# A change to a kernel

A Trainium2 kernel in raw Bass. Each change is traced through the code before it is run; then its result is given, and at the end why.

## The inputs

From the reference program:

~~~python
D_MODEL = 1024
BATCH = 1
SEQ = 128
DEPTH = 2
DEC_BATCH = 1
DEC_SEQ = 512
PAST_LEN = 128
GRID_W = 64
CHUNK = 128
EPS = 1e-6
GMLP_GROUPS = 4
GMLP_W = 256
CONV_W = 256
CONV_K = 31
RET_HEADS = 4
RET_DK = 64
RET_DV = 64
RET_W = RET_HEADS * RET_DV
MLA_HEADS = 4
MLA_Q_LORA = 192
MLA_KV_LORA = 128
MLA_NOPE = 64
MLA_ROPE = 32
MLA_V = 64
MLA_W = MLA_HEADS * MLA_V
MIX_W = GMLP_W + CONV_W + RET_W + MLA_W
ROPE_THETA = 10000.0
N_EXPERTS = 16
EXPERT_FF = 1024
EC_CAPACITY = 2
IN_SIZES = (GMLP_W, GMLP_W, CONV_W, CONV_W, RET_HEADS * RET_DK, RET_HEADS * RET_DK, RET_W, RET_W, RET_W, MLA_Q_LORA, MLA_KV_LORA, MLA_ROPE)
IN_W = sum(IN_SIZES)
F32 = jnp.float32
kernel_name = 'hybrid_prefix_diffusion_trunk'
~~~

The reference program's inputs, by name, type and shape:

~~~text
x_prompt: float32 [1, 128, 1024]
x_sample: float32 [1, 512, 1024]
cache_mla_ckv: float32 [1, 2, 128, 128]
cache_mla_kpe: float32 [1, 2, 128, 32]
state_ret: float32 [1, 2, 2, 4, 64, 64]
c: float32 [1, 1024]
c_ctx: float32 [1024]
w_mod: float32 [2, 1024, 6144]
b_mod: float32 [2, 6144]
norm1_g: float32 [2, 1024]
w_in: float32 [2, 1024, 2656]
sg_norm_g: float32 [2, 256]
sg_w: float32 [2, 4, 128, 128]
sg_b: float32 [2, 4, 128]
conv_w: float32 [2, 31, 256]
conv_b: float32 [2, 256]
conv_ln_g: float32 [2, 256]
conv_ln_b: float32 [2, 256]
conv_pw: float32 [2, 256, 256]
ret_decay_f: float32 [2, 4]
ret_decay_b: float32 [2, 4]
ret_gn_g: float32 [2, 256]
q_norm_g: float32 [2, 192]
w_uq: float32 [2, 192, 384]
kv_norm_g: float32 [2, 128]
w_ukv: float32 [2, 128, 512]
w_out: float32 [2, 1024, 1024]
norm2_g: float32 [2, 1024]
router: float32 [2, 1024, 16]
w_gate: float32 [2, 16, 1024, 1024]
w_up: float32 [2, 16, 1024, 1024]
w_down: float32 [2, 16, 1024, 1024]
final_norm_g: float32 [1024]
~~~

## The kernel

This version passes the check below. Parts that the changes do not touch are left out, as marked.

~~~python
from contextlib import ExitStack
import concourse.bass as bass
from concourse import mybir
import numpy as np
F32 = mybir.dt.float32
U32 = mybir.dt.uint32
ALU = mybir.AluOpType
ACT = mybir.ActivationFunctionType
AX = mybir.AxisListType
P = 128
D = 1024
KD = D // P
DEPTH = 2
TS, TP = 4, 1
NT = TS + TP
CTX = TS
# ... lines 17 to 21 left out
NG = GW // P
# ... lines 23 to 27 left out
QL, KL, ROPE, NOPE, QK = 192, 128, 32, 64, 96
MLA_IN = QL + KL + ROPE
EXPERTS, FF = 16, 1024
# ... lines 31 to 34 left out
STRIP = 32
SLOTS = CAPS + STRIP
GROWS = CAPS + CAPP
# ... lines 38 to 76 left out
PARTS = 4
HELD = (0, 1, 2, 5)
HELD_UNITS = [PARTS * g + i for g in HELD for i in range(PARTS - 1)]
# ... lines 80 to 86 left out
def mod_job(u):
    if u // PARTS not in HELD:
        return f"mod.{u}"
    return f"group.{u // PARTS}" if u % PARTS == PARTS - 1 else None
TOKEN_MAJOR = ("vg", "rv", "rgf", "rgb")
W_JOBS, T_JOBS, N_JOBS = [], [], []
for _s in STEPS:
# ... lines 94 to 99 left out
    elif _k == "norm1":
        W_JOBS += [f"{_k}.w{i}" for i in range(2)]
        T_JOBS += [f"{_k}.{i}" for i in range(4, KD + 2)]
    elif _k == "in":
        W_JOBS += ["mla_a.s", "mla_a.p", "mla_b"] if _a == "mla" else [f"{_a}.s", f"{_a}.p"] if _a in TOKEN_MAJOR else [f"{_a}.0", f"{_a}.1"]
        T_JOBS += ["ktok.0", "ktok.1", "ktok.p"] if _a == "rk" else []
    elif _k == "latents":
        T_JOBS += ["cq.0", "cq.1", "cq.p", "ckv.0", "ckv.1", "kpe.0", "kpe.1"]
    elif _k == "mla_q":
        W_JOBS += ["q.0", "q.1", "q.2"]
        T_JOBS += [f"qh.{h}" for h in range(HEADS)] + ["qh.p"]
# ... lines 111 to 124 left out
        W_JOBS += ["g1.s", "g1.p"]
    elif _k == "retention":
        N_JOBS += [f"kv.{t}" for t in range(NT)]
        N_JOBS += [f"rs.{_t}.{_h}" for _t in range(NT) for _h in range(2)]
        T_JOBS += [f"ro.{_t}.{_h}" for _t in range(NT) for _h in range(2)]
# ... lines 130 to 137 stand in the diff
    elif _k == "choose":
        T_JOBS += ["afft.s"]
    elif _k == "tables":
        T_JOBS += ["tables"]
    elif _k == "rows_g2":
        W_JOBS += ["g2.s", "g2.p"]
    if _k in ("att", "att_end"):
        for _i in [int(_a)] if _k == "att" else range(NBLOCK, ATT_STEPS):
            if weighed_at(_i) is not None:
                N_JOBS += [f"pv.{weighed_at(_i)}"]
            if turned_at(_i) is not None:
                T_JOBS += [f"pt.{turned_at(_i)}"] + ([f"pt.{turned_at(_i)}b"] if turned_at(_i) < NBLOCK - 1 else [])
for _jobs in (W_JOBS, T_JOBS, N_JOBS):
    if len(_jobs) % 2:
        _jobs.append("spare")
OUT_TILES = (CTX, *range(TS))
# ... lines 154 to 156 left out
T_EXPERT = 2
POOL_TILES = 3
COMBINED = EXPERTS * T_EXPERT
T_MOE = COMBINED + COMBINE
LAST = EXPERTS - 1
# ... lines 162 to 172 stand in the diff
        out[name] = (at, at + n)
        at += n
    return out, at
PAT, NPARAM = spans(PARAMS)
NGAIN = PAT["bmod"][1]
CAT, NCONST = spans(CONSTS)
NSMALL = 432
KEPT = PAT["router"][1]
START = 1
class Jobs:
    def __init__(self, jobs, moe, per_expert, done, out, ahead=0):
        self.at = {j: i for i, j in enumerate(jobs)}
        self.dense, self.layer, self.expert, self.done_sem, self.out_sem = len(jobs), len(jobs) + moe, per_expert, done, out
        self.ahead = ahead
        assert len(self.at) == len(jobs) and self.layer % 2 == 0 and per_expert % 2 == 0 and ahead % 2 == 0
    def index(self, job):
        return self.at[job] if isinstance(job, str) else self.dense + job
    def buf(self, job):
        return self.index(job) % 2
    def full(self, l, job, e=0):
        return l * self.layer + e * self.expert + self.index(job) + self.ahead
    def half(self, l, job, e=0):
        return l * (self.layer // 2) + e * (self.expert // 2) + self.index(job) // 2 + self.ahead // 2
    def claim(self, pe, l, job, e=0):
        pe.wait_ge(self.out_sem[self.buf(job)], START + self.half(l, job, e))
    def finish(self, ins):
        ins.then_inc(self.done_sem, 1)
    def wait(self, eng, l, job, e=0):
        eng.wait_ge(self.done_sem, START + self.full(l, job, e) + 1)
    def take(self, ins, job):
        ins.then_inc(self.out_sem[self.buf(job)], 1)
    def taken(self, eng, l, job, e=0):
        eng.wait_ge(self.out_sem[self.buf(job)], START + self.half(l, job, e) + 1)
# ... lines 206 to 217 left out
    def start_layer(self, l, before=0):
# ... lines 219 to 223 left out
    def wait(self, n):
        self.eng.wait_ge(self.sem, self.base + n)
# ... lines 226 to 231 left out
def build(nc, io):
    ctx = ExitStack()
    with ctx:
# ... lines 235 to 238 left out
        def carve(region, at, *dims, parts=(0, P)):
            n = int(np.prod(dims))
            v = region[parts[0]:parts[1], at:at + n]
            names = " ".join(f"d{i}" for i in range(len(dims)))
            return v.rearrange(f"p ({names}) -> p {names}", **{f"d{i}": d for i, d in enumerate(dims)}) if len(dims) > 1 else v
# ... lines 244 to 251 left out
        RING = 12
        ring_r = sb("ring", RING * 2 * D)
# ... lines 254 to 256 left out
        def par(name, *dims, parts=(0, P)):
            return carve(par_r, PAT[name][0], *(dims or (PARAMS[name],)), parts=parts)
        def con(name, *dims, parts=(0, P)):
            return carve(con_r, CAT[name][0], *(dims or (CONSTS[name],)), parts=parts)
# ... lines 261 to 268 left out
        A2 = carve(sb("scale2", KD * 2), 0, KD, 2)
        small_r = sb("stats", NSMALL)
        _at = [0]
        def small(*dims):
            v = carve(small_r, _at[0], *dims)
            _at[0] += int(np.prod(dims))
# ... lines 275 to 290 left out
        def room(n):
            r_at[0] += n
            assert r_at[0] <= RING * 2 * D
            return r_at[0] - n
        MLA0 = room(max(NT * MLA_IN, 3 * NTOK))
        mla = carve(ring_r, MLA0, NT, MLA_IN)
        prob = carve(ring_r, MLA0, 3, NTOK)
        LAT0 = room(HEADS * NTOK + HEADS * NKEY + 6 * GW + NKEY)
        qhT = carve(ring_r, LAT0, HEADS, NTOK, parts=(0, QK))
        khT = carve(ring_r, LAT0 + HEADS * NTOK, HEADS, NKEY)
        vall = carve(ring_r, LAT0 + HEADS * (NTOK + NKEY), 6, GW)
        ckvT = carve(ring_r, LAT0 + HEADS * (NTOK + NKEY) + 6 * GW, NKEY)
        kdk = carve(ring_r, LAT0, 2, NT, GW)
        otok = carve(ring_r, LAT0 + 2 * NT * GW, NT, 2 * GW)
        osq = carve(ring_r, LAT0 + 4 * NT * GW, NT, 2 * GW)
        QT0 = room(NG * NTOK)
        cqT = carve(ring_r, QT0, NG, NTOK)
        qT = carve(ring_r, QT0, NG, NTOK)
        UV0 = room(2 * NG * NTOK)
        uT = carve(ring_r, UV0, NG, NTOK)
        vg = carve(ring_r, UV0 + NG * NTOK, NT, GW)
        probT = carve(ring_r, UV0, 4, NTOK)
        sm = carve(ring_r, UV0, 2, 2, 2 * GW)
        GL0 = room(NG * CROW)
        glu = carve(ring_r, GL0, NG, CROW)
        csq = carve(ring_r, GL0, NG, NTOK)
        CA0 = room(NG * CVAL)
        cacc = carve(ring_r, CA0, NG, CVAL)
        zT = carve(ring_r, CA0, NG, NTOK)
        kvs = carve(ring_r, CA0, NT, 2, NG * NOPE)
        lat_sq = carve(ring_r, UV0, NT, QL + KL)
        rot_k = carve(ring_r, UV0 + NT * (QL + KL), TS, ROPE)
        rot_q = carve(ring_r, UV0, TS, HEADS, ROPE)
        CS0 = room(NG * NTOK)
        cscr = carve(ring_r, CS0, NG, NTOK)
        qdec = carve(ring_r, CS0, 2, NG, P)
        yct = carve(ring_r, CS0, NT, GW)
        KT0 = room(2 * NG * NTOK)
        kT = carve(ring_r, KT0, NG, NTOK)
        ktok = carve(ring_r, KT0 + NG * NTOK, NT, GW)
        qtok = carve(ring_r, KT0, NT, HEADS * QK)
        RV0 = room(3 * NT * GW)
        rv = carve(ring_r, RV0, NT, GW)
        gates = carve(ring_r, RV0 + NT * GW, 2, NT, GW)
        g1b = carve(h_r, 0, 2, D)
        qTd = carve(h_r, 2 * D, 2, NG, SAMPLE)
        otmp = carve(h_r, 2 * D, 2, HALFW)
        sret = carve(h_r, 2 * D + 2 * NG * SAMPLE, TS, 2, NG, NOPE)
# ... lines 339 to 346 stand in the diff
        def moe(*dims, parts=(0, P)):
            at = moe_at[0]
            moe_at[0] += int(np.prod(dims))
            assert moe_at[0] <= KD * NTOK
            return carve(h_r, at, *dims, parts=parts)
# ... lines 352 to 365 left out
        rows = xn_r[0:GROWS, 0:D]
        last_places, last_con = moe(2), moe(PROMPT)
        token_no = xn_r[:, CTX * D:CTX * D + SAMPLE]
        last_lat = xn_r[:, CTX * D + SAMPLE:CTX * D + 2 * SAMPLE]
        rows_h = nc.dram_tensor("moe_rows", (NTOK, D), F32, kind="Internal").ap()
        sums_h = nc.dram_tensor("moe_sums", (NTOK + DUMMY, D), F32, kind="Internal").ap()
# ... lines 372 to 375 left out
        T = Jobs(T_JOBS, T_MOE, T_EXPERT, sem("turned_done"), [sem("turned_out0"), sem("turned_out1")])
        N = Jobs(N_JOBS, 0, 0, sem("narrow_done"), [sem("narrow_out0"), sem("narrow_out1")])
# ... lines 378 to 404 left out
        s_out_half, s_out3, s_routed, s_tile_lg = sem("out_half_done"), sem("out3_landed"), sem("router_scaled"), sem("tile_logits_done")
# ... lines 406 to 417 left out
        def bank(R, job, rows=P):
            return {id(W): psW, id(T): psT, id(N): psN}[id(R)][0:rows, R.buf(job), :]
# ... lines 420 to 439 left out
        def _(sp):
# ... lines 441 to 497 left out
            def layer(l, more):
# ... lines 499 to 515 left out
                N.wait(sp, l, "lg.s")
# ... lines 517 to 555 left out
            sp.dma_start(stream_r[:, 0:D], io["final_g"].partition_broadcast(P)).then_inc(s_fg, 16)
# ... lines 557 to 562 left out
        def _(pe):
            mm = nc.tensor.matmul
# ... lines 565 to 655 left out
            def latents(l):
# ... lines 657 to 663 left out
                rows = [ctxt[:, t, :] for t in range(TS)] + [cache, ctxt[:, CTX, :]]
# ... lines 665 to 830 left out
            def retention(l):
# ... lines 832 to 834 left out
                for t in range(NT):
# ... lines 836 to 838 left out
                    for d in dirs:
                        for c in range(NG):
                            for half in range(2):
                                h = 2 * c + half
                                at = (d * NG + c) * 64
                                ins = mm(o[half * 64:half * 64 + 64, at:at + 64], kdk[:, d, t, h * 64:(h + 1) * 64], rv[:, t, h * 64:(h + 1) * 64], start=True, stop=True)
                    N.finish(ins)
                def ret_scores(t):
                    for half in range(2):
                        N.claim(pe, l, f"rs.{t}.{half}")
                    for c in range(NG):
                        for half in range(2):
                            p = slice(half * 64, half * 64 + 64)
                            ins = mm(bank(N, f"rs.{t}.{half}")[:, c * P:(c + 1) * P], kT[p, c, t * P:(t + 1) * P], qT[p, c, t * P:(t + 1) * P], start=True, stop=True)
                            if c == NG - 1:
                                N.finish(ins)
                def ret_cross(t):
# ... lines 856 to 858 left out
                    for half in range(2):
                        T.claim(pe, l, f"ro.{t}.{half}")
                    if t == CTX:
                        return
                    for d in range(2):
                        for c in range(NG):
                            for half in range(2):
                                p = slice(half * 64, half * 64 + 64)
                                first = t == (0 if d == 0 else TS - 1)
                                st = par("s0", 2, NG, NOPE)[p, d, c, :] if first else sret[p, t, d, c, :]
                                mm(bank(T, f"ro.{t}.{half}")[:, (d * NG + c) * 64:(d * NG + c + 1) * 64], qTd[p, d, c, t * P:(t + 1) * P], st,
                                   start=(d == 0 and c == 0), stop=False)
                def ret_inner(t):
                    for half in range(2):
                        N.taken(pe, l, f"rs.{t}.{half}")
                    for half in range(2):
                        for d in range(2):
                            for c in range(NG):
                                h = 2 * c + half
                                ins = mm(bank(T, f"ro.{t}.{half}")[:, (d * NG + c) * 64:(d * NG + c + 1) * 64], sm[:, t % 2, d, half * GW + c * P:half * GW + (c + 1) * P],
                                         rv[:, t, h * 64:(h + 1) * 64], start=(t == CTX and d == 0 and c == 0), stop=(d == 1 and c == NG - 1))
                        T.finish(ins)
# ... lines 881 to 888 left out
                for t in range(NT):
                    if t < NSTREAM:
                        if t == 0:
                            W.claim(pe, l, f"o.{CTX}")
# ... lines 893 to 897 left out
                W.claim(pe, l, "o.0")
# ... lines 899 to 906 left out
            def out_part(l, t, u, chunks):
                for k in chunks:
                    ins = mm(bank(W, f"o.{t}")[:, u * GW:(u + 1) * GW], yT[:, k, t * P:(t + 1) * P], out_weights[u][:, k, :],
                             start=(u % 2 == 0 and k == OTHERS[0]), stop=(u % 2 == 1 and k == RET_CHUNKS[-1]))
                return ins
            def out_turn(l, i, half):
                t = OUT_TILES[i]
                pe.wait_ge(s_res, 2 * (l * NT + i) + half + 1)
                o = bank(T, f"xt.{t}.{half}")
                transposes(l, f"xt.{t}.{half}", [(o[:, j * P:(j + 1) * P], x[:, t, (4 * half + j) * P:(4 * half + j + 1) * P]) for j in range(4)])
            def tile_logits(l, i):
                t = OUT_TILES[i]
# ... lines 919 to 932 stand in the diff
                    ins.then_inc(s_tile_lg, 1)
            def out_proj(l):
                for j in ("yc.1", "yc.p"):
                    T.taken(pe, l, j)
                for i, t in enumerate(OUT_TILES):
                    chunks = RET_CHUNKS if i < 2 else ALL
                    if i >= 2:
# ... lines 940 to 945 stand in the diff
                    out_part(l, t, 2, chunks)
                    if i == 0:
                        pe.wait_ge(s_out3, 16 * l + 16)
                    if i == NT - 1:
                        out_turn(l, i, 0)
                    W.finish(out_part(l, t, 3, ALL))
                    if i:
                        tile_logits(l, i - 1)
# ... lines 954 to 962 stand in the diff
                    ins = mm(bank(N, "bias.r", 2)[:, 0:EXPERTS], modT[:, 3 * KD + k, :], rt[:, k, 0:EXPERTS], start=(k == 0), stop=(k == KD - 1))
                N.finish(ins)
                N.taken(pe, l, "bias.r")
                N.claim(pe, l, "bias")
                for s_ in range(2):
                    ins = mm(bank(N, "bias")[:, s_ * EXPERTS:(s_ + 1) * EXPERTS], ident[0:2, s_:s_ + 1].broadcast_to([2, P]), bias_rows[0:2, :], start=True, stop=True)
                N.finish(ins)
            def choose(l, which):
                pe.wait_ge(s_aff, 2 * l + (2 if which == "s" else 1))
                o = bank(T, f"afft.{which}", EXPERTS)
                tiles = range(TS) if which == "s" else [CTX]
                transposes(l, f"afft.{which}", [(o[:, n * P:(n + 1) * P], aff[:, t, :]) for n, t in enumerate(tiles)])
            def turn_tables(l):
                pe.wait_ge(s_chosen, l + 1)
                T.claim(pe, l, "tables")
# ... lines 978 to 983 left out
                T.finish(ins)
            def rows_g2(l):
                N.taken(pe, l, "modc.5")
                W.claim(pe, l, "g2.s")
                o = bank(W, "g2.s")
                for k in range(KD):
                    ins = nc.tensor.transpose(o[:, k * P:(k + 1) * P], modT[:, 5 * KD + k, 1:2].broadcast_to([P, P]), ident)
                W.finish(ins)
                W.claim(pe, l, "g2.p")
                o = bank(W, "g2.p")
                for j in range(QW // P):
                    for q in range(4):
                        col = modT[:, 5 * KD + q * (QW // P) + j, 0:1].broadcast_to([P, STRIP])
                        ins = mm(o[q * STRIP:(q + 1) * STRIP, j * P:(j + 1) * P], col, ident, start=True, stop=True)
                W.finish(ins)
            def turn_rows_in(l, e, ahead):
                pe.wait_ge(s_rows, (l * EXPERTS + e + ahead) * 16 + 16)
                for i in range(T_EXPERT):
                    job = ahead * T_EXPERT + i
                    T.claim(pe, l, job, e)
                    if i == 0:
                        settle(pe)
                    for k in range(4):
                        ins = nc.tensor.transpose(bank(T, job)[:, k * GROWS:(k + 1) * GROWS], rows[:, (4 * i + k) * P:(4 * i + k + 1) * P], ident[0:GROWS, 0:GROWS])
                    T.finish(ins)
            def latent_gate_up(m):
                for k in range(KD):
                    pe.wait_ge(s_slot[k], (m + 1) * 32)
                    for w in range(2):
                        for h in range(2):
                            ins = mm(psW[h * 64:(h + 1) * 64, 0, w * HALFW:(w + 1) * HALFW], xT[:, k, 0:CAPS], ring[:, k, w, h * HALFW:(h + 1) * HALFW], start=(k == 0), stop=(k == KD - 1))
                ins.then_inc(s_lat_up, 1)
            def context_gate_up(m):
                for k in range(KD):
                    for w in range(2):
                        for q in range(4):
                            ins = mm(psW[q * STRIP:(q + 1) * STRIP, 1, w * QW:(w + 1) * QW], xT[:, k, CAPS:SLOTS],
# ... lines 1021 to 1073 left out
            def combine_latent(l, tiles):
                for t in tiles:
                    for c in range(2):
# ... lines 1077 to 1084 left out
                        mm(psW[:, 0, c * HALFW:(c + 1) * HALFW], sel, ye[p, :], start=True, stop=True).then_inc(s_odd_summed, 1)
# ... lines 1086 to 1184 left out
        def _(act):
# ... lines 1186 to 1189 left out
            def norm_std(n):
                act.wait_ge(s_ss, n + 1)
                A(std, ss, ACT.Sqrt, scale=1.0 / D, bias=con("eps")).then_inc(s_std, 1)
# ... lines 1193 to 1245 left out
            def decays(l):
                A(lgt[:, 0, :], par("dec"), ACT.Exp, scale=float(np.log(2.0))).then_inc(s_dexp, 1)
                act.wait_ge(s_dec, l + 1)
                A(lgt[:, 4, :], lgt[:, 1, :], ACT.Ln).then_inc(s_dlog, 1)
            def ret_tables(l):
                act.wait_ge(s_lg, l + 1)
                lg = lgt[:, 5, :]
# ... lines 1253 to 1295 left out
            for l in range(DEPTH):
                for s in STEPS:
# ... lines 1298 to 1307 left out
                    elif kind == "in":
# ... lines 1309 to 1329 left out
                        elif arg == "vg":
                            rows_out(l, "vg", vg)
                            act.wait_ge(s_vss, l + 1)
                            A(vstd, vss, ACT.Sqrt, scale=1.0 / GW, bias=con("eps")).then_inc(s_vstd, 1)
# ... lines 1334 to 1337 left out
                        if arg == "mla":
                            act.wait_ge(s_mss, l + 1)
                            A(mstd[:, 0, :], mss[:, 0, :], ACT.Sqrt, scale=1.0 / QL, bias=con("eps"))
                            A(mstd[:, 1, :], mss[:, 1, :], ACT.Sqrt, scale=1.0 / KL, bias=con("eps")).then_inc(s_mstd, 1)
                    elif kind == "latents":
                        act.wait_ge(s_lat, l + 1)
                        act.dma_start(io["new_ckv"][0, bass.ds(l, 1)].rearrange("l p n -> (l p) n"), ctxt[:, CTX, 0:KL]).then_inc(s_ctx_out, 16)
                        act.dma_start(io["new_kpe"][0, bass.ds(l, 1)].rearrange("l p n -> (l p) n"), ctxt[:, CTX, KL:KL + ROPE]).then_inc(s_ctx_out, 16)
# ... lines 1346 to 1373 left out
                    elif kind == "conv_var":
                        out(N, l, "var", cstd, bank(N, "var")[:, 0:NT], ACT.Sqrt, bias=con("eps"))
                        W.taken(act, l, "cstd")
                        for c in range(NG):
                            A(zT[:, c, :], cscr[:, c, :], ACT.Silu, scale=par("lng")[:, c:c + 1], bias=par("lnb")[:, c:c + 1]).then_inc(s_z, 1)
# ... lines 1379 to 1389 left out
                    elif kind == "rows_g1":
                        for s_, job in ((1, "g1.s"), (0, "g1.p")):
                            out(W, l, job, g1b[:, s_, :], bank(W, job))
                    elif kind == "retention":
# ... lines 1394 to 1401 left out
                        def ret_std(t):
                            act.wait_ge(s_ovar, l * NT + t + 1)
                            A(rdev[:, t, :], rvar[:, t, :], ACT.Sqrt, scale=1.0 / NOPE, bias=con("eps")).then_inc(s_ostd, 1)
# ... lines 1405 to 1421 left out
                        turned_rows_out(l, "yc", 2 * NG, par("gng"))
# ... lines 1423 to 1425 left out
                    elif kind == "out":
                        def square(i, half):
                            t = OUT_TILES[i]
                            act.wait_ge(s_res, 2 * (l * NT + i) + half + 1)
                            c = slice(half * HALFW, (half + 1) * HALFW)
# ... lines 1431 to 1440 stand in the diff
                            A(std[:, tiles], ss[:, tiles], ACT.Sqrt, scale=1.0 / D, bias=con("eps")).then_inc(s_std2, 1)
                            act.wait_ge(s_centred, n + 1)
                            A(aff[:, tiles], aff[:, tiles], ACT.Exp).then_inc(s_lexp, 1)
                        for i, t in enumerate(OUT_TILES):
                            if i:
                                x_out(i - 1)
                            for half in range(2):
                                if 2 * i + half:
                                    act.wait_ge(s_unit_sq, 2 * (l * NT + i) + half)
                                square(i, half)
                                if i == NT - 1 and half == 0:
# ... lines 1452 to 1458 stand in the diff
                        act.dma_start(sums_h[t * P:(t + 1) * P], x[:, t, :]).then_inc(s_x_kept, 16)
                        act.wait_ge(s_rstd2, 2 * l + 2)
                        for t in range(NT):
                            A(xn[:, t, :], x[:, t, :], ACT.Identity, scale=rstd[:, t:t + 1]).then_inc(s_rows_ready, 1)
                        act.wait_ge(s_rows_ready, NT * l + NT)
                        settle(act)
                        act.dma_start(rows_h.rearrange("(t p) d -> p t d", p=P), xn).then_inc(s_rows_kept, 16)
                    elif kind == "rows_g2":
                        W.wait(act, l, "g2.s")
                        A(g2l[0:64], bank(W, "g2.s")[0:64, 0:HALFW], ACT.Identity)
                        W.take(A(g2l[64:P], bank(W, "g2.s")[64:P, HALFW:2 * HALFW], ACT.Identity), "g2.s")
                        out(W, l, "g2.p", g2q, bank(W, "g2.p")[:, 0:QW])
                for i, (R, jobs) in enumerate(RINGS):
                    if "spare" in R.at:
                        out(R, l, "spare", spare[:, i], bank(R, "spare")[:, 0:2])
                def gathered(e, ahead):
                    job = ahead * T_EXPERT
                    T.wait(act, l, job, e)
                    for k in range(4):
                        for s_, lo, n in ((1, 0, CAPS), (0, CAPS, CAPP)):
                            ins = A(xT[:, k, lo:lo + n], bank(T, job)[:, k * GROWS + lo:k * GROWS + lo + n], ACT.Identity,
                                    scale=A2[:, k, s_:s_ + 1], bias=modT[:, 3 * KD + k, s_:s_ + 1])
                    T.take(ins, job)
# ... lines 1482 to 1510 left out
                if l + 1 < DEPTH:
                    squares_in(l + 1)
            A(root, con("eps"), ACT.Sqrt)
            for t in range(NT):
                x_summed(DEPTH - 1, t)
                A(ring[:, t, 0, :], x[:, t, :], ACT.Square, accum_out=ss_unit[:, t, 0:1]).then_inc(s_last_sq, 1)
                act.wait_ge(s_last_sq, t + 1)
                A(std[:, t:t + 1], ss_unit[:, t, 0:1], ACT.Sqrt, scale=1.0 / D, bias=con("eps")).then_inc(s_last_std, 1)
# ... lines 1519 to 1522 left out
        def _(dve):
# ... lines 1524 to 1557 left out
            def scales(l, dst, sc, gain):
                V.scalar_tensor_tensor(dst, sc, 1.0, gain.unsqueeze(2).broadcast_to([P, KD, 2]), ALU.add, ALU.mult).then_inc(s_scale, 1)
# ... lines 1560 to 1574 left out
            def decays(l):
                dve.wait_ge(s_dexp, l + 1)
                y, u, d, z, ln, lg = (lgt[:, i, :] for i in range(6))
# ... lines 1578 to 1588 left out
                V.tensor_scalar(kd[:, HEADS:2 * HEADS], lg[:, HEADS:2 * HEADS], con("kpos")[:, 1:2], None, ALU.mult).then_inc(s_lg, 1)
            def latents(l):
# ... lines 1591 to 1609 left out
                V.tensor_tensor(ctxt[:, :, 0:KL], ctxt[:, :, 0:KL], par("kvg").unsqueeze(1).broadcast_to([P, NT, KL]), ALU.mult).then_inc(s_lat, 1)
            def rotate_queries(l):
# ... lines 1612 to 1615 left out
                for i in range(4):
                    lo, other = i * (ROPE // 4), (i ^ 1) * (ROPE // 4)
                    sin = con("sin", TS, ROPE)[:, :, lo:lo + ROPE // 4].unsqueeze(2).broadcast_to(shape)
# ... lines 1619 to 1636 left out
                            last[c] = mark(V.tensor_scalar(cacc[:, c, :], src, w[:, c, 0:1], par("convb")[:, c:c + 1], ALU.mult, ALU.add))
# ... lines 1638 to 1644 left out
            def spatial_norm(l):
# ... lines 1646 to 1653 left out
                V.tensor_tensor(vg, vg, vrstd.unsqueeze(2).broadcast_to([P, NT, GW]), ALU.mult).then_inc(s_vn, 1)
# ... lines 1655 to 1673 left out
                    W.take(V.scalar_tensor_tensor(dst, src, par("sgg")[:, c:c + 1], sgb[:, c, :].unsqueeze(1).broadcast_to([P, NT, P]), ALU.mult, ALU.add), job)
# ... lines 1675 to 1739 left out
            def centre(l, t):
# ... lines 1741 to 1743 left out
                V.scalar_tensor_tensor(heads(t), rsums[:, t, :].unsqueeze(2).broadcast_to([P, 8, NOPE]), 1.0 / NOPE, heads(t), ALU.mult, ALU.add).then_inc(s_ocen, 1)
# ... lines 1745 to 1748 left out
            def ret_finish(l, t):
                dve.wait_ge(s_ostd, l * NT + t + 1)
                link(V.reciprocal(rrstd[:, t, :], rdev[:, t, :]))
                ins = V.tensor_tensor(heads(t), heads(t), rrstd[:, t, :].unsqueeze(2).broadcast_to([P, 8, NOPE]), ALU.mult)
# ... lines 1753 to 1781 left out
            def residual(l, i, half):
                t = OUT_TILES[i]
                s_ = int(t != CTX)
# ... lines 1785 to 1792 left out
                ins = V.tensor_tensor(otmp[:, half], bank(W, f"o.{t}")[:, c], g1b[:, s_, c], ALU.mult)
                if half:
                    W.take(ins, f"o.{t}")
                    W.taken(dve, l, f"o.{t}")
                else:
                    link(ins)
                V.tensor_tensor(x[:, t, c], x[:, t, c], otmp[:, half], ALU.add).then_inc(s_res, 1)
# ... lines 1800 to 1815 stand in the diff
                n, width = 2 * l + which, len(sides)
                dve.wait_ge(s_unit_sq, 2 * (l * NT + last) + 2)
                V.tensor_reduce(ss[:, tiles], ss_unit[:, tiles, 0:2], AX.X, ALU.add).then_inc(s_ss2, 1)
                dve.wait_ge(s_std2, n + 1)
                V.reciprocal(rstd[:, tiles], std[:, tiles]).then_inc(s_rstd2, 1)
                dve.wait_ge(s_rstd2, n + 1)
# ... lines 1822 to 1825 left out
                N.take(ins, job)
                N.taken(dve, l, job)
                a = aff[:, tiles]
                def each(v):
                    return v[:, tiles].unsqueeze(2).broadcast_to([P, width, EXPERTS])
# ... lines 1831 to 1836 left out
            def choose(l, which):
                for job, lo, hi, at, cap in ((("afft.s", 0, SAMPLE, 0, CAPS), ("afft.p", SAMPLE, NTOK, CAPS, CAPP))[which],):
                    w = work[:, lo:hi]
                    T.wait(dve, l, job)
                    T.take(V.tensor_copy(w, bank(T, job, EXPERTS)[:, 0:hi - lo]), job)
                    T.taken(dve, l, job)
                    for r in range(cap // 8):
                        c = slice(at + 8 * r, at + 8 * r + 8)
# ... lines 1845 to 1853 left out
                for j, src in enumerate((found, values)):
                    lat, con_ = (spread[:, GROWS + (2 * j + i) * P:GROWS + (2 * j + i + 1) * P] for i in range(2))
                    V.tensor_copy(lat.rearrange("e (c s) -> e c s", c=2), src[:, 0:CAPS].unsqueeze(1).broadcast_to([EXPERTS, 2, CAPS]))
                    ins = V.tensor_copy(con_.rearrange("e (q s) -> e q s", q=4)[:, :, 0:CAPP], src[:, CAPS:GROWS].unsqueeze(1).broadcast_to([EXPERTS, 4, CAPP]))
                ins.then_inc(s_chosen, 1)
            def make_tables(l):
                T.wait(dve, l, "tables")
                o = bank(T, "tables")
                V.tensor_scalar(tables[0:GROWS, 0], o[0:GROWS, 0:EXPERTS], con("rows")[0:GROWS, 0:1], None, ALU.add)
                for j, step in ((1, 2.0), (2, 4.0)):
                    V.tensor_scalar(tables[:, j], o[:, j * EXPERTS:(j + 1) * EXPERTS], step, con("rows")[:, j:j + 1], ALU.mult, ALU.add)
                V.tensor_copy(last_places, o[:, EXPERTS:3 * EXPERTS].rearrange("p (a e) -> p a e", a=2)[:, :, LAST])
                T.take(V.tensor_copy(slot_gates, o[:, 3 * EXPERTS:5 * EXPERTS].rearrange("p (a e) -> p a e", a=2)), "tables")
# ... lines 1867 to 1871 left out
            def gathered(l, e, ahead):
                job = ahead * T_EXPERT + 1
                T.wait(dve, l, job, e)
                for k in range(4):
                    for s_, lo, n in ((1, 0, CAPS), (0, CAPS, CAPP)):
                        ins = V.tensor_scalar(xT[:, 4 + k, lo:lo + n], bank(T, job)[:, k * GROWS + lo:k * GROWS + lo + n],
                                              A2[:, 4 + k, s_:s_ + 1], modT[:, 3 * KD + 4 + k, s_:s_ + 1], ALU.mult, ALU.add)
                T.take(ins, job)
# ... lines 1880 to 1897 left out
            def combined(l, t):
# ... lines 1899 to 1912 left out
                for c in range(2):
# ... lines 1914 to 1919 left out
                    T.take(ins, job)
            l_ = [0]
            dve.wait_ge(s_consts, 16)
            for l in range(DEPTH):
                l_[0] = l
                chain.start_layer(l)
                for s in STEPS:
# ... lines 1927 to 1929 left out
                    elif kind == "norm1":
# ... lines 1931 to 1937 left out
                        scales(l, A1, modT[:, KD:2 * KD, :], par("n1g"))
# ... lines 1939 to 1966 left out
                    elif kind == "out":
                        N.taken(dve, l, "modc.4")
                        scales(l, A2, modT[:, 4 * KD:5 * KD, :], par("n2g"))
                        dve.wait_ge(s_yc, NT * l + NT)
                        route_weights(l)
                        for j in ("g1.s", "g1.p"):
                            W.taken(dve, l, j)
                        for i in range(NT):
                            if i:
# ... lines 1976 to 1986 stand in the diff
                chain.end_layer()
                make_tables(l)
                gathered(l, 0, 0)
                for j in ("g2.s", "g2.p"):
                    W.taken(dve, l, j)
# ... lines 1992 to 1995 left out
                if l + 1 < DEPTH:
# ... lines 1997 to 1999 left out
            def gained(t):
                combined(DEPTH - 1, t)
                if t == CTX:
                    for c in range(2):
                        T.taken(dve, DEPTH - 1, sum_job(t, c))
                V.tensor_tensor(xn[:, t, :], x[:, t, :], stream_r[:, 0:D], ALU.mult).then_inc(s_gained, 1)
# ... lines 2006 to 2018 left out
        def _(pool):
            Q = nc.gpsimd
            with pool.Fori(0, DEPTH) as l:
# ... lines 2022 to 2029 left out
                for d in range(2):
                    Q.tensor_tensor(qTd[:, d].rearrange("p c (t n) -> p c t n", t=TS), qT[:, :, 0:SAMPLE].rearrange("p c (t n) -> p c t n", t=TS),
                                    qdec[:, d].unsqueeze(2).broadcast_to([P, NG, TS, P]), ALU.mult).then_inc(s_qtd, 1)
# ... lines 2033 to 2036 left out
                for d in range(2):
                    Q.tensor_tensor(kdk[:, d].rearrange("p t (h n) -> p t h n", h=HEADS), ktok.rearrange("p t (h n) -> p t h n", h=HEADS),
                                    kd[:, d * HEADS:(d + 1) * HEADS].unsqueeze(1).unsqueeze(3).broadcast_to([P, NT, HEADS, NOPE]), ALU.mult).then_inc(s_kdk, 1)
# ... lines 2040 to 2048 left out
                N.wait(pool, l, "lg.s")
# ... lines 2050 to 2052 left out
                def gather(e):
                    Q.indirect_dma_start(rows, None, rows_h, bass.IndirectOffsetOnAxis(tables[0:GROWS, 0, e:e + 1], 0)).then_inc(s_rows, 16)
# ... lines 2055 to 2081 left out
_OUT_SHAPES = (("y_prompt", (1, PROMPT, D)), ("y_sample", (1, SAMPLE, D)), ("new_ckv", (1, DEPTH, P, KL)),
               ("new_kpe", (1, DEPTH, P, ROPE)), ("new_state", (1, DEPTH, 2, HEADS, NOPE, NOPE)))
_BIG = ("x_prompt", "x_sample", "w_mod", "w_in", "w_out", "w_gate", "w_up", "w_down")
def _constants():
    c = np.zeros((P, NCONST), np.float32)
    def put(name, v):
        lo, hi = CAT[name]
        c[:, lo:hi] = np.asarray(v, np.float32).reshape(-1, hi - lo)
    j, i = np.arange(P)[:, None], np.arange(P)[None, :]
    put("ident", np.eye(P))
    put("mean", np.full((P, P), 1.0 / GW))
    put("expo", np.concatenate([np.maximum(i - j, 0), np.maximum(j - i, 0)], 1))
    put("mask", np.concatenate([i >= j, j >= i], 1) * float(NOPE) ** -0.5)
    put("qpos", np.concatenate([np.tile(i + 1, (P, 1)), np.tile(P - i, (P, 1))], 1))
    put("kpos", np.concatenate([P - 1 - j, j], 1))
    tok = np.arange(SAMPLE)
    inv = (np.float32(10000.0) ** (-np.arange(0, ROPE // 2, 2, dtype=np.float32) / np.float32(ROPE // 2))).astype(np.float32)
    ra, ca = ((v.astype(np.float32)[:, None] * inv) for v in (tok // 64, tok % 64))
    ang = np.concatenate([ra, ra, ca, ca], 1).reshape(TS, P, ROPE).transpose(1, 0, 2)
    sign = np.repeat(np.array([-1.0, 1.0, -1.0, 1.0], np.float32), ROPE // 4)
    put("cos", np.cos(ang))
    put("sin", np.sin(ang) * sign)
    p = np.arange(P)
# ... lines 2105 to 2110 stand in the diff
    out = np.zeros((DEPTH, P, NPARAM), np.float32)
    def put(name, v, rows=slice(0, P), cols=None):
        lo, hi = PAT[name]
        lo, hi = (lo, hi) if cols is None else (lo + cols[0], lo + cols[1])
        out[:, rows, lo:hi] = v.reshape(DEPTH, -1, hi - lo)
    def columns(v):
        return v.reshape(DEPTH, -1, P).transpose(0, 2, 1)
    def everywhere(v):
        return np.repeat(v.reshape(DEPTH, 1, -1), P, axis=1)
# ... lines 2120 to 2126 stand in the diff
    put("dec", everywhere(df), cols=(0, 4))
    put("dec", everywhere(db), cols=(4, 8))
    for half in range(2):
        rows = slice(64 * half, 64 * half + 64)
        put("dec", everywhere(df[:, half::2])[:, :64], rows, (8, 10))
        put("dec", everywhere(db[:, half::2])[:, :64], rows, (10, 12))
        put("sgb", everywhere(a["sg_b"][:, half::2])[:, :64], rows)
    put("convw", a["conv_w"].reshape(DEPTH, TAPS, NG, P).transpose(0, 3, 2, 1))
    put("sgw", a["sg_w"].transpose(0, 3, 1, 2))
    put("pw", a["conv_pw"].reshape(DEPTH, NG, P, GW).transpose(0, 2, 1, 3))
    put("qg", everywhere(a["q_norm_g"]))
    put("kvg", everywhere(a["kv_norm_g"]))
    put("wuq", a["w_uq"][:, 0:P], cols=(0, HEADS * QK))
    put("wuq", a["w_uq"][:, P:QL], slice(0, QL - P), (HEADS * QK, 2 * HEADS * QK))
    put("wukv", a["w_ukv"])
    put("cache", a["cache_mla_ckv"][0], cols=(0, KL))
    put("cache", a["cache_mla_kpe"][0], cols=(KL, KL + ROPE))
    put("s0", a["state_ret"][0].reshape(DEPTH, 2, NG, P, NOPE).transpose(0, 3, 1, 2, 4))
    return out
def kernel(**inputs):
    import concourse.bacc as bacc
    from concourse.bass_utils import run_bass_kernel_spmd
    a = {k: np.ascontiguousarray(v) for k, v in inputs.items()}
    arrays = {k: a[k] for k in _BIG}
    cond = np.zeros((P, KD, STRIP), np.float32)
    cond[:, :, 0:2] = np.stack([a["c_ctx"], a["c"][0]]).reshape(2, KD, P).transpose(2, 1, 0)
    arrays["cond"] = cond.reshape(P, KD * STRIP)
# ... lines 2154 to 2162 left out
~~~

## The check

Each version is built for the chip and then run in the instruction-level simulator with its race detector on. The run must end, and the outputs must be finite and agree with the reference within bounds. A version can fail by a data race, a semaphore race, a deadlock, NaN or inf, wrong values, a read of memory that it has not written, or a refusal by the build. The simulator fills memory that was never written with NaN and refuses most reads of bytes that still belong to an earlier tile. The race detector takes semaphore waits and drains, with what follows from them, as order. Queue order serves between TensorE's matmuls and transposes, except in the row-tile case below; on another engine it does not order a compute instruction's write after an earlier compute instruction's read, whatever the distance. It also counts as data races, when nothing orders them, two engines on one PSUM bank and 32-partition quadrant, reads included; two matmuls from different row tiles of one tiling mode into one bank and quadrant; and two Pool instructions in which different Q7 cores both read or both write the same 16 partitions, the cores being counted from each operand's start partition. A wait on an engine's compute instruction covers its earlier compute instructions. Most reads of SBUF or PSUM bytes last written under another tensor's name are refused, padding included.

## Change 1, to the kernel above

~~~diff
--- before.py
+++ after.py
@@ -130,8 +130,8 @@
         T_JOBS += ["yc.0", "yc.1", "yc.p"]
     elif _k == "out":
         W_JOBS += [f"o.{_t}" for _t in (CTX, *range(TS))]
-        T_JOBS += [f"xt.{_t}.{_h}" for _t in (CTX, 0, 1) for _h in range(2)] + ["afft.p"]
-        T_JOBS += [f"xt.{_t}.{_h}" for _t in (2, 3) for _h in range(2)]
+        T_JOBS += [_j for _t in (CTX, 0, 1) for _j in (f"xt.{_t}.0", f"xt.{_t}.1", f"lq.{_t}")] + ["afft.p"]
+        T_JOBS += ["xt.2.0", "xt.2.1", "xt.3.0", "lq.2", "xt.3.1", "lq.3"]
         N_JOBS += ["lg.p", "lg.s"]
     elif _k == "router_bias":
         N_JOBS += ["bias.r", "bias"]
@@ -162,11 +162,11 @@
 LAST_JOB = {("in", g): (f"{g}.p" if g in TOKEN_MAJOR else f"{g}.1") for g in IN_AT}
 LAST_JOB[("in", "mla_a")], LAST_JOB[("in", "mla_b")] = "mla_a.p", "mla_b"
 LAST_JOB.update({("out", i): f"o.{TS - 1}" for i in range(NSTREAM)})
-PARAMS = dict(n1g=KD, n2g=KD, bmod=48, router=KD * STRIP, sgg=NG, convb=NG, lng=NG, lnb=NG, gng=NG, dec=12,
+PARAMS = dict(n1g=KD, n2g=KD, bmod=48, router=KD * EXPERTS, sgg=NG, convb=NG, lng=NG, lnb=NG, gng=NG, dec=12,
               convw=NG * TAPS, sgb=NG * P, sgw=HEADS * P, pw=NG * GW, qg=QL, kvg=KL, wuq=2 * HEADS * QK,
               wukv=HEADS * 2 * NOPE, cache=KL + ROPE, s0=2 * NG * NOPE)
 CONSTS = dict(ident=P, mean=P, expo=2 * P, mask=2 * P, qpos=2 * P, kpos=2, cos=TS * ROPE,
-              sin=TS * ROPE, eps=1, strips=2 * PARTS, rows=3)
+              sin=TS * ROPE, eps=1, strips=2 * PARTS, rows=3, fold=EXPERTS)
 def spans(sizes):
     out, at = {}, 0
     for name, n in sizes.items():
@@ -339,8 +339,9 @@
         TAIL_SLOT = 10
         out3 = carve(ring_r, UV0, KD, GW)
         x_turned = carve(ring_r, TAIL_SLOT * 2 * D, 2, KD, P)
-        routed = carve(ring_r, (TAIL_SLOT + 1) * 2 * D, 2, KD, EXPERTS)
-        squares = carve(ring_r, (TAIL_SLOT + 1) * 2 * D + 2 * KD * EXPERTS, D)
+        routed = carve(ring_r, (TAIL_SLOT + 1) * 2 * D, 2, KD, STRIP)
+        squares = carve(ring_r, (TAIL_SLOT + 1) * 2 * D + 2 * KD * STRIP, D)
+        logit_parts = carve(ring_r, (TAIL_SLOT + 1) * 2 * D + 2 * KD * STRIP + D, 2, P)
         OUT3_SLOTS = range(UV0 // (2 * D), (UV0 + KD * GW - 1) // (2 * D) + 1)
         masks = carve(ring_r, GL0, 2, 2, NG * P)
         moe_at = [0]
@@ -919,14 +920,20 @@
                 s_ = int(t != CTX)
                 for half in range(2):
                     T.taken(pe, l, f"xt.{t}.{half}")
-                if i < 2:
-                    N.claim(pe, l, "lg.s" if s_ else "lg.p")
                 if i == 0:
                     pe.wait_ge(s_routed, l + 1)
-                at = t * EXPERTS if s_ else 0
+                T.claim(pe, l, f"lq.{t}")
                 for k in range(KD):
-                    ins = mm(bank(N, "lg.s" if s_ else "lg.p")[:, at:at + EXPERTS], x_turned[:, i % 2, k, :], routed[:, s_, k, :],
-                             start=(i < 2 and k == 0), stop=(t >= TS - 1 and k == KD - 1))
+                    q = k % PARTS
+                    ins = mm(bank(T, f"lq.{t}")[q * STRIP:(q + 1) * STRIP, 0:P], routed[:, s_, k, :], x_turned[:, i % 2, k, :], start=(k < PARTS), stop=(k >= PARTS))
+                T.finish(ins)
+            def fold_logits(l, i):
+                t = OUT_TILES[i]
+                job, at = ("lg.p", 0) if t == CTX else ("lg.s", t * EXPERTS)
+                T.taken(pe, l, f"lq.{t}")
+                if i < 2:
+                    N.claim(pe, l, job)
+                ins = mm(bank(N, job)[:, at:at + EXPERTS], logit_parts[:, i % 2, :], con("fold"), start=(i < 2), stop=(t >= TS - 1))
                 if t >= TS - 1:
                     N.finish(ins)
                 else:
@@ -940,6 +947,8 @@
                         W.claim(pe, l, f"o.{t}")
                     out_part(l, t, 0, chunks)
                     out_part(l, t, 1, chunks).then_inc(s_out_half, 1)
+                    if i > 1:
+                        fold_logits(l, i - 2)
                     if i:
                         out_turn(l, i - 1, 0)
                         out_turn(l, i - 1, 1)
@@ -954,9 +963,11 @@
                     if i == 3:
                         choose(l, "p")
                 out_turn(l, NT - 1, 1)
+                fold_logits(l, NT - 2)
                 tile_logits(l, NT - 1)
+                fold_logits(l, NT - 1)
             def router_bias(l):
-                rt = par("router", KD, STRIP)
+                rt = par("router", KD, EXPERTS)
                 N.taken(pe, l, "modc.3")
                 N.claim(pe, l, "bias.r")
                 for k in range(KD):
@@ -1431,10 +1442,8 @@
                             A(squares[:, c], x[:, t, c], ACT.Square, accum_out=ss_unit[:, t, half:half + 1]).then_inc(s_unit_sq, 1)
                         def x_out(i):
                             t = OUT_TILES[i]
-                            if i == 2:
-                                N.wait(act, l, "lg.p")
-                            elif i > 2:
-                                act.wait_ge(s_tile_lg, l * TS - l + i - 2)
+                            if i >= 2:
+                                T.wait(act, l, f"lq.{OUT_TILES[i - 2]}")
                             out(T, l, f"xt.{t}.0", x_turned[:, i % 2, 0:4, :].rearrange("p k n -> p (k n)"), bank(T, f"xt.{t}.0"))
                         def routing(tiles, n):
                             act.wait_ge(s_ss2, n + 1)
@@ -1452,7 +1461,7 @@
                                     x_out(i)
                             if i < NT - 1:
                                 act.dma_start(sums_h[t * P:(t + 1) * P], x[:, t, :]).then_inc(s_x_kept, 16)
-                            if i == 2:
+                            if i == 3:
                                 routing(slice(CTX, NT), 2 * l)
                                 A(root, con("eps"), ACT.Sqrt)
                         routing(slice(0, TS), 2 * l + 1)
@@ -1800,16 +1809,24 @@
             def x_out(l, i):
                 t = OUT_TILES[i]
                 T.wait(dve, l, f"xt.{t}.1")
-                if i == 2:
-                    N.wait(dve, l, "lg.p")
-                elif i > 2:
-                    dve.wait_ge(s_tile_lg, l * TS - l + i - 2)
+                if i >= 2:
+                    T.wait(dve, l, f"lq.{OUT_TILES[i - 2]}")
                 T.take(V.tensor_copy(x_turned[:, i % 2, 4:8, :].rearrange("p k n -> p (k n)"), bank(T, f"xt.{t}.1")), f"xt.{t}.1")
+            def parts_out(l, i):
+                t = OUT_TILES[i]
+                if i >= 2:
+                    if OUT_TILES[i - 2] == CTX:
+                        N.wait(dve, l, "lg.p")
+                    else:
+                        dve.wait_ge(s_tile_lg, (TS - 1) * l + i - 2)
+                T.wait(dve, l, f"lq.{t}")
+                T.take(V.tensor_copy(logit_parts[:, i % 2, :], bank(T, f"lq.{t}")[:, 0:P]), f"lq.{t}")
             def route_weights(l):
-                rt = par("router", KD, STRIP)[:, :, 0:EXPERTS]
+                rt = par("router", KD, EXPERTS)
                 dve.wait_ge(s_scale, 2 * l + 2)
+                V.memset(routed[:, :, :, EXPERTS:STRIP], 0.0)
                 for s_ in range(2):
-                    ins = V.tensor_tensor(routed[:, s_], rt, A2[:, :, s_:s_ + 1].broadcast_to([P, KD, EXPERTS]), ALU.mult)
+                    ins = V.tensor_tensor(routed[:, s_, :, 0:EXPERTS], rt, A2[:, :, s_:s_ + 1].broadcast_to([P, KD, EXPERTS]), ALU.mult)
                 ins.then_inc(s_routed, 1)
             def affinity(l, which):
                 tiles, sides, job, last = ((slice(CTX, NT), [CTX], "lg.p", 0), (slice(0, TS), range(TS), "lg.s", NT - 1))[which]
@@ -1976,11 +1993,13 @@
                                 x_out(l, i - 1)
                             for half in range(2):
                                 residual(l, i, half)
-                            if i == 2:
+                            if i:
+                                parts_out(l, i - 1)
+                            if i == 3:
                                 affinity(l, 0)
-                            if i == 3:
                                 choose(l, 1)
                         x_out(l, NT - 1)
+                        parts_out(l, NT - 1)
                         affinity(l, 1)
                     elif kind == "choose":
                         choose(l, 0)
@@ -2105,6 +2124,7 @@
     q, slot = p // STRIP, p % STRIP
     put("rows", np.stack([SAMPLE * (p >= CAPS), p // CAPS, q + 4 * np.where(slot < CAPP, SAMPLE, NTOK + slot - CAPP)], 1))
     put("strips", np.stack([p == STRIP * q_ + c_ for q_ in range(PARTS) for c_ in range(2)], 1))
+    put("fold", p[:, None] % STRIP == np.arange(EXPERTS)[None, :])
     put("eps", np.full((P, 1), EPS))
     return c
 def _params(a):
@@ -2120,7 +2140,7 @@
     for name, key in (("n1g", "norm1_g"), ("n2g", "norm2_g"), ("bmod", "b_mod"), ("sgg", "sg_norm_g"), ("convb", "conv_b"),
                       ("lng", "conv_ln_g"), ("lnb", "conv_ln_b"), ("gng", "ret_gn_g")):
         put(name, columns(a[key]))
-    rt = np.zeros((DEPTH, P, KD, STRIP), np.float32)
+    rt = np.zeros((DEPTH, P, KD, EXPERTS), np.float32)
     rt[..., 0:EXPERTS] = a["router"].reshape(DEPTH, KD, P, EXPERTS).transpose(0, 2, 1, 3)
     put("router", rt)
     df, db = a["ret_decay_f"], a["ret_decay_b"]
~~~

### Trace

1. The diff, hunk by hunk.
   - `T_JOBS`: adds five `lq.t` jobs, and moves `xt.3.1` after `lq.2`.
   - `PARAMS`/`CONSTS`: router goes from KD*32 to KD*16, and constant `fold=16` is added.
   - Ring tail: `routed` widens to 32 columns, `squares` shifts, and new `logit_parts` [2,P] follows.
   - PE: `tile_logits` writes four strips into a T bank, and new `fold_logits` writes `lg.p`/`lg.s`.
   - `out_proj`: fold calls are added. `router_bias`: new `rt` shape.
   - ACT: `x_out` now waits on `lq`, and the first `routing` moves from i=2 to i=3.
   - DVE: `x_out` wait changes, `parts_out` is new, `route_weights` gains a memset, and `affinity(l, 0)` moves to i=3.
   - Host: the `fold` table and a narrower router array.

2. Does PE finish T jobs in list order? `done_sem` counts positions, so this is essential. With xt.4.0 at index j the list runs xt.4.0 j, xt.4.1 j+1, lq.4 j+2, xt.0.0 j+3, xt.0.1 j+4, lq.0 j+5, xt.1.0 j+6, xt.1.1 j+7, lq.1 j+8, afft.p j+9, xt.2.0 j+10, xt.2.1 j+11, xt.3.0 j+12, lq.2 j+13, xt.3.1 j+14, lq.3 j+15.
   PE order: trip 1 gives xt.4.*, lq.4. Trip 2 gives xt.0.*, lq.0. Trip 3 gives xt.1.*, lq.1, then `choose(l, "p")`. Trip 4 gives xt.2.*, `out_turn(l, i, 0)` = xt.3.0, lq.2. After the loop come xt.3.1 and lq.3. The two sequences agree item by item.

3. The job count rises from 11 to 16, which flips parity. `if len(_jobs) % 2: _jobs.append("spare")` restores evenness, and ACT takes a spare generically through `if "spare" in R.at`. PE's spare lines are left out. Names stay unique, so the length assert holds.

4. Deadlock, first trips: DVE trip 1 does `x_out(0)`, both residuals, then `parts_out(0)`. PE trip 1 issues xt.4.*, finishes o.0, then waits for both xt.4 takes and issues lq.4. Residual needs o.0, which is issued before lq.4, so nothing circles. In trip 2 `fold_logits(0)` waits for lq.4 taken, which `parts_out(0)` supplies before DVE's trip 2. xt.0.1 (j+4) claims the buffer of lq.4 (j+2), already taken.

5. Deadlock, trip 3, where routing moved: PE runs fold(1), which needs lq.0 taken in DVE trip 2. It then issues xt.1.*, o.2 and lq.1, and `choose` waits `s_aff` 2l+1. ACT runs `x_out(2)`, the squares of tile 3, then `routing`, waiting for `s_ss2`. DVE runs `x_out(2)`, both residuals, `parts_out(2)`, `affinity(l, 0)`, which raises `s_ss2`, then `choose(l, 1)`.
   lq.1 needs only xt.1.0 and xt.1.1 taken, both earlier on ACT and DVE. affinity needs ACT's exp, which ACT reaches after its squares, which need only the residuals. The chain runs to an end.

6. Deadlock, last trip: fold(2) needs lq.1 taken in DVE trip 3. xt.2.1 (j+11) claims after afft.p (j+9), taken in `choose(l, 1)`. xt.3.0 (j+12) needs xt.2.0 taken, ACT's `x_out(3)` at the start of its trip 4. It also needs the first half residual, which uses columns ready before W's finish through the unchanged half-tile path.
   lq.2 (j+13) needs xt.2.1 taken. xt.3.1 (j+14) needs xt.3.0 taken by ACT's `x_out(4)`, called between the two squares. fold(3) needs `parts_out(3)`, which precedes DVE's `x_out(4)`. lq.3 (j+15) claims after lq.2, and fold(4) waits for `parts_out(4)`. All are satisfiable.

7. Reuse of `x_turned[:, i % 2]`: writers at i=2 wait `T.wait(..., f"lq.{OUT_TILES[i - 2]}")`, that is lq.4. At i=3 it is lq.0, at i=4 lq.1. Each covers the eight matmuls that read that buffer, since `T.finish(ins)` sits on the last. ACT and DVE both carry the wait.

8. Reuse of `logit_parts[:, i % 2]`: i=2 waits `N.wait(dve, l, "lg.p")` (fold 0). i=3 waits `s_tile_lg >= 3l+1` (fold 1), and i=4 waits 3l+2 (fold 2). Increments come from t=0, 1, 2 only, three a layer, so `(TS - 1) * l` is the right base. PE reads after `T.taken`, whose increment is on the copy itself.

9. Could the strips clobber each other? Strip q takes k=q with start and k=q+4 without. The Trainium skill's PSUM page states that `first_mm` clears the bank only on the quadrants written, so each 32-partition strip is its own group. All use 128 contraction rows, hence one row tile, and the column tiles are disjoint. The shapes fit: routed [128,32] against x_turned [128,128] yields [32,128].

10. Fold: logit_parts [128 strips, 128 tokens] against fold [128,16] gives [128,16]. `p % 32 == e` sums the four strips. Rows 16 to 31 of a strip have zero weight, but NaN times zero would spoil the sum. Are they finite? `V.memset(routed[:, :, :, EXPERTS:STRIP], 0.0)` closes that, and `s_routed` on a later DVE instruction covers it.
    For lg.s, start occurs only at i=1. The other tiles' columns then find clear bits and overwrite, with no second start to spoil sums.

11. Space in slot 11: `routed` 512, `squares` 1024, `logit_parts` 256, total 1792 of 2048. The wider tail lies over old `gates` bytes, or bytes past them. DVE's writes come after `dve.wait_ge(s_yc, NT * l + NT)`, and ACT's squares after `s_res`, which follows it. All are views of the one `ring` tensor, so the name does not change.
    SP's refill waits `N.wait(sp, l, "lg.s")`, now fold(4), which follows every read of routed and logit_parts. SP's exact slot lines are left out.

12. Param and const: `rt` [P,8,16] fits 128 columns in both users, and the host array agrees. SBUF shrinks by 128 columns a copy of the params against 16 more constants. The new DVE copy reads one PSUM tensor into SBUF as fp32, which is legal.

13. Moved affinity: `lg.p` is taken one trip later. Does `lg.s` then stall? It is the next N job, in the other buffer, so its claim does not depend on lg.p being taken. The T buffers' increments from ACT and DVE are serialised by claims, so no wait can be met by the wrong increment.

14. Nothing found fails. The riskiest new access is DVE's rewrite of `logit_parts` while an older fold may read it, closed by `dve.wait_ge(s_tile_lg, (TS - 1) * l + i - 2)` and the lg.p wait. Residual doubt lies in unprinted spare and SP lines, and in rounding near routing ties from the new summation order. The forecast is that it passes.

Verdict before the run: it passes the check (chance of passing: 86 in 100).

### Result

The version passed the check. It also gave the right result on a Trainium2 chip.

## Why change 1 passed

A near version deadlocked:

~~~text
DeadlockException: Deadlock detected!
simulate(): machine quiescent with 13 timeline(s) still parked — deadlock:
  Core 0: DVE waits for PE, PE waits for ACT, ACT waits for DVE.
  The program has branches, so an instruction said to be still to come may never run.
  Core 0: DVE is stuck at I-6839 (TensorCopy, kernel.py:1823): turned_done (Sem103) is 76 and must be >= 77. PE I-2307 (Matmult, kernel.py:928) would add 1, but comes 8 instructions after I-2299, where PE is stuck; 116 more instructions would add to it.
  Core 0: PE is stuck at I-2299 (EventSemaphore, just before kernel.py:928): turned_out1 (Sem105) is 37 and must be >= 38. ACT I-5580 (Activation, kernel.p
~~~

From that version to this one:

~~~diff
--- before.py
+++ after.py
@@ -1462,5 +1462,5 @@
                             if i < NT - 1:
                                 act.dma_start(sums_h[t * P:(t + 1) * P], x[:, t, :]).then_inc(s_x_kept, 16)
-                            if i == 2:
+                            if i == 3:
                                 routing(slice(CTX, NT), 2 * l)
                                 A(root, con("eps"), ACT.Sqrt)
~~~

The easiest place to break was the agreement between ACT and DVE on when the first routing happens. ACT's `routing` blocks on `act.wait_ge(s_ss2, n + 1)`, which DVE raises in `affinity(l, 0)`, now run in DVE's trip i = 3 after `parts_out(l, 2)`. That copy waits for lq.1. PE issues lq.1 only after xt.1.0 has been taken, and ACT takes it in `x_out(2)`, at the start of its own trip i = 3. So ACT must reach that call before blocking: `if i == 3:` puts `routing` after it.

The near version kept `if i == 2:` and blocked one trip early. Its message shows the cycle: DVE stuck at I-6839, a TensorCopy, with `turned_done` at 76 of 77. The increment would come from PE I-2307, 8 instructions after PE's stuck I-2299. That fits the last of the eight lq matmuls. PE lacks one `turned_out1` increment, owed by ACT I-5580. The job is likely lq.1 and the missing take xt.1.0; the message names neither.

The kernel before the change also had `if i == 2:`. There `affinity(l, 0)` ran in DVE's trip 2, after `x_out(l, 1)` and with no lq wait, so `s_ss2` did not depend on `x_out(2)`. The rule, that a blocking wait must not precede on its own queue the instruction its producer depends on, comes from the code and the message.

The trace in hindsight. The forecast was right. Step 5 decided it: it walked the moved routing and found that lq.1 needs only takes issued earlier on ACT and DVE, which is the order the near version lacked. Step 5 is false in one detail, "the squares of tile 3": in that trip i = 3 and `OUT_TILES[3]` is 2, so tile 2 is squared. The conclusion stands. The indices j to j+15, the rise from 11 to 16 jobs, three `s_tile_lg` increments a layer and 1792 of 2048 columns recount correctly. Steps 3 and 11 rested partly on left-out lines, PE's spare handling and SP's refill. The passing result settles those doubts for this version, and the rounding doubt for the inputs tested.

To carry over. When a job and its copy are added ahead of a step that another engine waits for, follow that wait's producer back through the new job to every engine, and check that the waiting engine issues its own contribution before it blocks.
